# A change to a kernel

A Trainium2 kernel in Tile for eight cores. Each change is traced through the code before it is run; then its result is given, and at the end why.

## The inputs

From the reference program:

~~~python
D_MODEL = 2048
BATCH = 1
SEQ = 256
DEPTH = 1
CTX_LEN = 256
GRID_W = 64
MIX_WIDTH = D_MODEL
HYENA_WIDTH = MIX_WIDTH // 2
HYENA_GROUPS = 8
HYENA_PROJ = 3 * HYENA_WIDTH
FILTER_BANDS = 16
FILTER_EMB = 1 + 2 * FILTER_BANDS
FILTER_HIDDEN = 64
FILTER_TARGET = 1e-2
FILTER_FAST_PCT = 0.3
FILTER_SLOW_PCT = 1.5
GLA_HEADS = 8
GLA_DV = (MIX_WIDTH - HYENA_WIDTH) // GLA_HEADS
GLA_DK = GLA_DV // 2
GLA_QK = GLA_HEADS * GLA_DK
GLA_V = GLA_HEADS * GLA_DV
GLA_RANK = 16
GLA_GATE_TAU = 16.0
GLA_CHUNK = 64
GLA_STATE_COLS = GLA_QK + GLA_V + 2 * GLA_RANK
GLA_PROJ = GLA_STATE_COLS + GLA_QK + GLA_V
IN_WIDTH = HYENA_PROJ + GLA_PROJ
D_FF = 5632
NORM_EPS = 1e-6
kernel_name = 'hybrid_hyena_gla_dit_block'
~~~

The reference program's inputs, by name, type and shape, before any split over the cores:

~~~text
x: bfloat16 [1, 256, 2048]
c: bfloat16 [1, 2048]
ctx: bfloat16 [1, 256, 2048]
c_ctx: bfloat16 [2048]
w_mod: bfloat16 [1, 2048, 12288]
b_mod: bfloat16 [1, 12288]
g_attn: bfloat16 [1, 2048]
w_in: bfloat16 [1, 2048, 6176]
hy_conv: bfloat16 [1, 3, 3072]
hy_w1: bfloat16 [1, 33, 64]
hy_b1: bfloat16 [1, 64]
hy_freq: bfloat16 [1, 64]
hy_w2: bfloat16 [1, 64, 64]
hy_b2: bfloat16 [1, 64]
hy_w3: bfloat16 [1, 64, 2048]
hy_bias: bfloat16 [1, 1024]
hy_out_g: bfloat16 [1, 1024]
gla_wg_f: bfloat16 [1, 16, 512]
gla_bg_f: bfloat16 [1, 512]
gla_wg_b: bfloat16 [1, 16, 512]
gla_bg_b: bfloat16 [1, 512]
gla_out_g: bfloat16 [1, 128]
w_out: bfloat16 [1, 2048, 2048]
g_ffn: bfloat16 [1, 2048]
ffn_w_up: bfloat16 [1, 2048, 11264]
ffn_conv: bfloat16 [1, 3, 3, 5632]
ffn_w_down: bfloat16 [1, 5632, 2048]
g_final: bfloat16 [2048]
~~~

## The kernel

This version passes the check below. Parts that the changes do not touch are left out, as marked.

~~~python
import numpy as np
import ml_dtypes
import concourse.bass as bass
from concourse import mybir
from concourse.replica_groups import get_hbm_peer
BF = mybir.dt.bfloat16
F32 = mybir.dt.float32
U8 = mybir.dt.uint8
ACT = mybir.ActivationFunctionType
ALU = mybir.AluOpType
CORES = ("core_a", "core_b", "hbm")
SLICES = ("hbm", "core_a", "core_b")
GROUPS = [list(range(8))]
EPS = 1e-6
SIGMA = [4 * (r % 2) + r // 2 for r in range(8)]
PE_CONV = (2, 4, 5)
def input_shard_spec():
    last = lambda n, ax: (None,) * (n - 1) + (ax,)
    return {
        "x": last(3, "hbm"),
        "ctx": last(3, "hbm"),
        "w_in": (None, "hbm", None),
# ... lines 23 to 34 left out
    }
def _constants():
    bf = ml_dtypes.bfloat16
    n = np.arange(128)
    ident = np.eye(128)
# ... lines 40 to 43 left out
    ang = 2 * np.pi * j * (f + 0.5) / 512
    def tiles(a):
        return a.reshape(2, 128, 256).transpose(1, 0, 2).reshape(128, 512)
    dft = np.concatenate([tiles(np.cos(ang)), tiles(np.sin(ang)), tiles(np.cos(ang).T), tiles(np.sin(ang).T)], axis=1).astype(bf)
    mask = (n[:, None] <= n[None, :]).astype(np.uint8)
    mask = np.concatenate([mask, mask], axis=1)
# ... lines 50 to 69 left out
def kernel(tc, ins, outs):
# ... lines 71 to 75 left out
    c_mask = nc.inline_tensor(mask_np, name="c_mask")
# ... lines 77 to 79 left out
    V, S, G, P, SP = nc.vector, nc.scalar, nc.gpsimd, nc.tensor, nc.sync
    pid_s, pid_g, pid_v, pid_a = SP.partition_id(), G.partition_id(), V.partition_id(), S.partition_id()
    my_v = pid_v % 2
# ... lines 83 to 86 left out
    with tc.sbuf_pool(name="sb", bufs=1) as sb, tc.psum_pool(name="ps", bufs=4) as pp, tc.manual_schedule():
        BUFS = {"s16": 3, "s8": 7, "s4": 6, "t2": 6, "t1": 10, "tu": 6}
        def st(shape, dt=BF, name=None, tag=None):
            if tag is None:
                return sb.tile(shape, dt, name=name)
            return sb.tile(shape, dt, name=name, tag=tag, bufs=BUFS[tag])
        def bank(dt=F32, name="bank"):
            return pp.tile([128, 512 if dt == F32 else 1024], dt, name=name, tag="bank", bufs=4)
        def big(name):
            return pp.tile([128, 2, 512], F32, name=name, tag="big", bufs=2)
        def after(later, first):
            tc.add_manual_dep(later.ins, first.ins.name, mybir.DependencyInfo(mybir.DependencyClass.Sync, mybir.DependencyReason.DATA))
        queue = []
        def load(dst, src, depth=4, gate=None):
            d = SP.dma_start(out=dst, in_=src)
            if gate is not None:
                after(d, gate)
            if len(queue) >= depth:
                after(d, queue[-depth])
            queue.append(d)
            return d
        def flat(ap, p="p a b -> p (a b)"):
            return ap.rearrange(p)
        S.preload_act_table_set("silu_and_others")
        crow = st([32, 128], name="crow")
        S.dma_start(out=crow[0:16, :], in_=ins["c"].rearrange("a (k p) -> (a k) p", p=128))
        S.dma_start(out=crow[16:32, :], in_=ins["c_ctx"].rearrange("(k p) -> k p", p=128))
        csm = st([128, 256], name="csm")
        S.dma_start(out=csm[:], in_=c_small[:, :])
        ident, ones = csm[:, 0:128], csm[:, 128:256]
# ... lines 117 to 120 left out
        for dst, src in ((cin, cr), (xin, xr)):
# ... lines 122 to 124 left out
        wmod = ins["w_mod"].rearrange("a (k p) (s n) -> p (a k) s n", p=128, s=6)
        def load_mod(dst, sec, k0, k1, depth=4, gate=None):
            return load(dst, wmod[:, k0:k1, sec, bass.ds(slice_s, 256)], depth, gate)
        for s in (0, 1):
            load_mod(wm1[:, 0:8, s, :], s, 0, 8)
        cf = st([128, 129], F32, name="cf")
        G.dma_start(out=cf[:], in_=c_f32[:, :])
        identf, epst = cf[:, 0:128], cf[:, 128:129]
        bmod = st([1, 6, 256], name="bmod")
        G.dma_start(out=bmod[:], in_=ins["b_mod"].rearrange("a (s n) -> a s n", s=6)[:, :, bass.ds(slice_g, 256)])
        rowa = st([4, 128], name="rowa")
        G.dma_start(out=rowa[0:2, :], in_=ins["g_attn"].rearrange("a (j p) -> (a j) p", p=128))
        G.dma_start(out=rowa[2:4, :], in_=ins["g_ffn"].rearrange("a (j p) -> (a j) p", p=128))
# ... lines 138 to 141 left out
        wg = st([32, 128], name="wg")
# ... lines 143 to 151 left out
        sqv = st([128, 1024], name="sqv", tag="t2")
        def square(col, src, eng):
            if eng is S:
                return S.activation(sqj[:], src, ACT.Square, accum_out=ssq[:, col:col + 1])
            return V.scalar_tensor_tensor(sqv[:], src, 1.0, src, ALU.mult, ALU.mult, accum_out=ssq[:, col:col + 1])
# ... lines 157 to 169 left out
        with tc.collective(replica_groups=GROUPS, shared_outs=[modall[:], ssall[:]], sems=2) as cc:
# ... lines 171 to 174 left out
            zt = st([33, 256], F32, name="zt", tag="t1")
            G.dma_start(out=zt[:], in_=c_zt[:, :])
            w1b = st([33, 64], name="w1b")
            G.dma_start(out=w1b[:], in_=ins["hy_w1"].rearrange("a k n -> (a k) n"))
            fvec = st([64, 3], name="fvec")
            with nc.allow_non_contiguous_dma("64 element vectors"):
                for i, nm in enumerate(("hy_b1", "hy_freq", "hy_b2")):
                    G.dma_start(out=fvec[:, i:i + 1], in_=ins[nm].rearrange("a n -> n a"))
            w2b = st([64, 64], name="w2b")
            G.dma_start(out=w2b[:], in_=ins["hy_w2"].rearrange("a k n -> (a k) n"))
            w3b = st([64, 2, 128], name="w3b")
            w3r = ins["hy_w3"].rearrange("a k (s n) -> (a k) s n", s=2)
            G.dma_start(out=w3b[:], in_=w3r[:, :, bass.ds(pid_g * 128, 128)])
            prA = bank(BF)
            P.transpose(prA[:, 0:4], rowa[:], ident[0:4, 0:4])
            prm = st([128, 4], F32, name="prm")
            V.tensor_copy(prm[:], prA[:, 0:4])
            pm = bank(name="pm")
            def gemv(k0, k1):
                for k in range(k0, k1):
                    for b in range(4):
                        P.matmul(pm[:, 2 * b:2 * b + 2], lhsT=wm1[:, k, b // 2, (b % 2) * 128:(b % 2 + 1) * 128], rhs=sc[:, k:k + 17:16], start=(k == 0 and b == 0), stop=False, skip_group_check=True)
            gemv(0, 8)
            sst = st([128, 4], F32, name="sst")
            V.tensor_tensor(sst[:], ssall[:, 0, :], ssall[:, 1, :], ALU.add)
            rst = st([128, 4], F32, name="rst")
            S.activation(rst[:], sst[:], ACT.Ln, scale=1.0 / 2048, bias=epst)
            S.activation(rst[:], rst[:], ACT.Exp, scale=-0.5)
            def scale_rows(src, t, col):
                V.tensor_scalar(src[:, t, :], src[:, t, :], rst[:, col:col + 1], None, ALU.mult)
            def normalise(key, src, t, col, eng):
                pb = bank(BF)
                for k in range(8):
                    P.transpose(pb[:, k * 128:(k + 1) * 128], src[:, t, k * 128:(k + 1) * 128], ident)
                dst = xT[key][:, :, t * 128:(t + 1) * 128]
                if eng is S:
                    S.activation(dst, pb[:].rearrange("p (k n) -> p k n", k=8), ACT.Copy)
                else:
                    V.tensor_copy(dst, pb[:].rearrange("p (k n) -> p k n", k=8))
            scale_rows(cin, 0, 0)
            scale_rows(cin, 1, 1)
            gemv(8, 16)
            for b in range(4):
                P.matmul(pm[:, 2 * b:2 * b + 2], lhsT=bmod[:, b // 2, (b % 2) * 128:(b % 2 + 1) * 128], rhs=onesr[:, 0:2], start=False, stop=(b == 3), skip_group_check=True)
            V.tensor_copy(mine[:, :, 2:4], pm[:, 0:4].rearrange("p (j c) -> p j c", j=2))
            for j in range(2):
                last_mine = V.tensor_scalar(mine[:, j, 0:2], pm[:, 4 + 2 * j:6 + 2 * j], 1.0, prm[:, j:j + 1], ALU.add, ALU.mult)
            inc1 = cc.remote_dma_broadcast_einops(modall[:], flat(mine[:]), remote_sem=cc.sems[1], repeat="R p f -> S p R f")
            cc.wait_inc(cc.sems[1], inc1, acquire=[modall[:]])
            scale_rows(xin, 0, 2)
            scale_rows(xin, 1, 3)
            normalise("c", cin, 0, 0, S)
            normalise("c", cin, 1, 1, V)
            normalise("x", xin, 0, 2, S)
            normalise("x", xin, 1, 3, V)
            S.preload_act_table_set("silu_and_others")
        win = ins["w_in"].rearrange("a (k p) n -> p (a k) n", p=128)
        wA = st([128, 8, 416], name="wA", tag="s16")
        wQ = st([128, 8, 384], name="wQ")
        wH = st([128, 3, 8, 256], name="wH", tag="s16")
        def load_in(dst, col, step, width, gate=None, split=1):
            n = 8 // split
            for k in range(0, 8, n):
                src = win[:, k:k + n, bass.ds(q_s * step + col, width)] if step else win[:, k:k + n, col:col + width]
                load(dst[:, k:k + n, :], src, gate=gate)
        load_in(wA[:, :, 0:128], 3072, 128, 128)
        load_in(wA[:, :, 128:384], 3584, 256, 256, gate=last_mine, split=2)
# ... lines 242 to 247 left out
        dftr = c_dft[:, :].rearrange("p (a b c) -> p a b c", a=4, b=2)
        load(dft[:, 0:2], dftr[:, 0:2])
        load(dft[:, 2:4], dftr[:, 2:4])
        xsl = st([128, 2, 256], name="xsl")
        load(xsl[:], xr[:, :, bass.ds(q_s * 256, 256)])
        wO = st([128, 16, 256], name="wO", tag="s8")
        wor = ins["w_out"].rearrange("a (k p) n -> p (a k) n", p=128)
        for k in (8, 12, 0, 4):
            load(wO[:, k:k + 4, :], wor[:, k:k + 4, :])
        wm2 = {}
        for s in (2, 4, 3):
            wm2[s] = st([128, 16, 256], name="wm2_%d" % s, tag="s8")
            for k in range(0, 16, 4):
                load_mod(wm2[s][:, k:k + 4, :], s, k, k + 4)
        pcore = st([128, 768], name="pcore")
        G.dma_start(out=pcore[:], in_=c_pcore[bass.ds(pid_g, 1), :, :].rearrange("a p n -> p (a n)"))
        dec = pcore[:, 0:512].rearrange("p (t n) -> p t n", t=2)
        qsel, ksel = pcore[:, 512:640], pcore[:, 640:768]
        G.dma_start(out=wg[0:16, 0:64], in_=ins["gla_wg_f"].rearrange("a k n -> (a k) n"))
        G.dma_start(out=wg[16:32, 64:128], in_=ins["gla_wg_b"].rearrange("a k n -> (a k) n"))
        rowb = st([12, 128], name="rowb")
        G.dma_start(out=rowb[0:9, :], in_=ins["hy_conv"].rearrange("a k (s n) -> (a k s) n", s=3)[:, bass.ds(pid_g * 128, 128)])
        G.dma_start(out=rowb[9:10, :], in_=ins["hy_out_g"][:, :])
        G.dma_start(out=rowb[10:11, :], in_=ins["gla_out_g"][:, :])
        G.dma_start(out=rowb[11:12, 0:64], in_=ins["gla_bg_f"][:, :])
        G.dma_start(out=rowb[11:12, 64:128], in_=ins["gla_bg_b"][:, :])
        msel = st([128, 4, 8], F32, name="msel")
        V.tensor_copy(msel[:], modall[:].rearrange("p (q e) f -> p q e f", e=2)[:, :, bass.ds(my_v, 1), :].rearrange("p q e f -> p q (e f)"))
        for key, o in (("c", 1), ("x", 0)):
            for k in range(8):
                q, j = k // 2, k % 2
                V.tensor_scalar(xT[key][:, k, :], xT[key][:, k, :], msel[:, q, 4 * j + o:4 * j + o + 1], msel[:, q, 4 * j + 2 + o:4 * j + 3 + o], ALU.mult, ALU.add)
        cx, xx = xT["c"], xT["x"]
        w1f = st([33, 64], F32, name="w1f")
        V.tensor_copy(w1f[:], w1b[:])
        fv = st([64, 3], F32, name="fv")
        V.tensor_copy(fv[:], fvec[:])
        frq = st([64, 1], F32, name="frq")
        V.tensor_scalar(frq[:], fv[:, 1:2], float(1.0 / (2 * np.pi)), None, ALU.mult)
        w2f = st([64, 64], F32, name="w2f")
        V.tensor_copy(w2f[:], w2b[:])
        MAGIC = 12582912.0
        def sine(dst, src, bias):
            u = st([64, 256], F32, name="su", tag="t1")
            r = st([64, 256], F32, name="sr", tag="t1")
            V.tensor_scalar(u[:], src, bias, frq[:], ALU.add, ALU.mult)
            V.tensor_scalar(r[:], u[:], MAGIC, None, ALU.add)
            V.tensor_scalar(r[:], r[:], MAGIC, None, ALU.subtract)
            V.tensor_tensor(u[:], u[:], r[:], ALU.subtract)
            S.activation(dst, u[:], ACT.Sin, scale=6.283185)
        f1 = st([64, 256], F32, name="f1", tag="t1")
        f2 = st([64, 256], F32, name="f2", tag="t1")
        pf1 = bank()
        P.matmul(pf1[0:64, 0:256], lhsT=w1f[:], rhs=zt[:], start=True, stop=True)
        sine(f1[:], pf1[0:64, 0:256], fv[:, 0:1])
        pf2 = bank()
        P.matmul(pf2[0:64, 0:256], lhsT=w2f[:], rhs=f1[:], start=True, stop=True)
        sine(f2[:], pf2[0:64, 0:256], fv[:, 2:3])
        w3f = st([64, 256], F32, name="w3f", tag="t1")
        V.tensor_copy(w3f[:], flat(w3b[:]))
        S.preload_act_table_set("natural_log_exp_and_others")
        payA = st([128, 2, 224], name="payA")
        payB = st([128, 2, 160], name="payB")
        payQ = st([128, 512], name="payQ")
        payG = st([128, 256], name="payG")
        payH = st([128, 3, 256], name="payH")
        recA = st([128, 2, 224], name="recA")
        recB = st([128, 2, 160], name="recB")
        recQ = st([128, 512], name="recQ")
        recG = st([128, 256], name="recG")
        recH = [st([128, 256], name="recH%d" % s) for s in range(3)]
        yall = [st([128, 8, 256], name="yall%d" % i, tag="s4") for i in range(2)]
        ymine = st([128, 2, 256], name="ymine")
        mixer_outs = [recA, recB, recQ, recG] + recH + yall
        with tc.collective(replica_groups=GROUPS, shared_outs=[a[:] for a in mixer_outs], sems=9) as cc:
            def swap(dst, src, sem):
                for arm in tc.SwitchCoreId([mybir.EngineType.Pool]):
                    pr = get_hbm_peer(arm.pa)
                    cc.remote_dma(dst, src, remote_sem=cc.sems[sem], pid=pr.peer_pid, routing_id=pr.peer_routing_id, dma_engine_mask=pr.peer_dma_mask)
                cc.wait_inc(cc.sems[sem], 16, acquire=[dst])
            def gather(dst, src, sem):
                inc = cc.remote_dma_broadcast_einops(dst, src, remote_sem=cc.sems[sem], repeat="R p f -> S p R f")
                cc.wait_inc(cc.sems[sem], inc, acquire=[dst])
            mem = lambda ap, i: ap.rearrange("p t (m n) -> p t m n", m=2)[:, :, bass.ds(i, 1), :].rearrange("p t m n -> p t (m n)")
            pc_ = big("pctx")
            for k in range(8):
# ... lines 334 to 337 left out
            S.activation(payA[:, :, 192:224], pc_[:, :, 384:416], ACT.Copy)
            swap(recA[:], payA[:], 0)
            px_ = big("pxvr")
            for k in range(8):
                for t in range(2):
                    P.matmul(px_[:, t, 0:288], lhsT=xx[:, k, t * 128:(t + 1) * 128], rhs=wA[:, k, 128:416], start=(k == 0), stop=(k == 7))
            S.activation(payB[:, :, 0:128], mem(px_[:, :, 0:256], peer_a), ACT.Copy)
            S.activation(payB[:, :, 128:160], px_[:, :, 256:288], ACT.Copy)
            swap(recB[:], payB[:], 1)
            ckv = st([128, 2, 192], name="ckv")
            xv = st([128, 2, 128], name="xv")
            rs = st([128, 4, 32], name="rs")
            V.tensor_tensor(rs[:, 2:4, :], pc_[:, :, 384:416], recA[:, :, 192:224], ALU.add)
            V.tensor_tensor(ckv[:, :, 0:64], mem(pc_[:, :, 0:128], my_v), recA[:, :, 0:64], ALU.add)
            V.tensor_tensor(ckv[:, :, 64:192], mem(pc_[:, :, 128:384], my_v), recA[:, :, 64:192], ALU.add)
            V.tensor_tensor(rs[:, 0:2, :], px_[:, :, 256:288], recB[:, :, 128:160], ALU.add)
            V.tensor_tensor(xv[:], mem(px_[:, :, 0:256], my_v), recB[:, :, 0:128], ALU.add)
            p_q = bank()
            for i, lo in ((0, 0), (1, None)):
# ... lines 357 to 359 left out
            swap(recQ[:], payQ[:], 2)
            def pair_features(w):
                ph = bank()
                for m in range(2):
                    for k in range(8):
                        P.matmul(ph[:, m * 256:(m + 1) * 256], lhsT=w[:, k, m * 128:(m + 1) * 128], rhs=xx[:, k, :], start=(k == 0), stop=(k == 7))
                return ph
            def part(ph, i):
                return ph[:].rearrange("p (m n) -> p m n", m=2)[:, bass.ds(i, 1), :].rearrange("p m n -> p (m n)")
            p_g = pair_features(wQ[:, :, 128:384])
            S.activation(payG[:], part(p_g, peer_a), ACT.Copy)
# ... lines 371 to 390 left out
            cvs = {}
            def hyena_in(s):
                ph = pair_features(wH[:, s, :, :])
                S.activation(payH[:, s, :], part(ph, peer_a), ACT.Copy)
                swap(recH[s][:], payH[:, s, :], 4 + s)
                return ph
            def hyena_conv(s, ph):
                u = st([128, 256], F32, name="u%d" % s, tag="tu")
                V.tensor_tensor(u[:], part(ph, my_v), recH[s][:], ALU.add)
                t = st([128, 256], F32, name="cv%d" % s, tag="tu")
                S.activation(t[:], u[:], ACT.Copy, scale=tap(s, 1))
                V.scalar_tensor_tensor(t[:, 1:256], u[:, 0:255], tap(s, 0), t[:, 1:256], ALU.mult, ALU.add)
                V.scalar_tensor_tensor(t[:, 0:255], u[:, 1:256], tap(s, 2), t[:, 0:255], ALU.mult, ALU.add)
                cvs[s] = t
# ... lines 405 to 407 left out
            V.tensor_tensor(la[0:64, :], lmn[0:64, :], lab[0:64, :], ALU.subtract)
            V.tensor_tensor(la[64:128, 1:512], lab[64:128, 0:511], lmn[64:128, 0:511], ALU.subtract)
            A = st([128, 512], F32, name="A", tag="t2")
            V.tensor_tensor_scan(A[:], la[:], zer[:], 0.0, ALU.add, ALU.add)
            mp = st([128, 2], F32, name="mp")
            mn = st([128, 2], F32, name="mn")
# ... lines 414 to 419 left out
            V.tensor_scalar(rf[64:128, 1:2], A[64:128, 256:257], 1.0 / 16, None, ALU.mult)
            eq = st([128, 256], F32, name="eq", tag="t1")
            ek = st([128, 256], F32, name="ek", tag="t1")
            wc = st([128, 256], name="wc")
            for c in range(2):
                sl = slice(c * 128, (c + 1) * 128)
                S.activation(ek[:, sl], A[:, sl], ACT.Exp, scale=-1.0 / 16, bias=mp[:, c:c + 1])
                S.activation(eq[:, sl], A[:, sl], ACT.Exp, scale=1.0 / 16, bias=mn[:, c:c + 1])
            S.activation(wc[:], A[:, 256:512], ACT.Exp, scale=-1.0 / 16, bias=rf[:, 0:1])
            ph1 = hyena_in(1)
            pq2 = bank()
            P.matmul(pq2[:, 0:256], lhsT=qsel, rhs=payQ[:, 0:256], start=True, stop=False)
            P.matmul(pq2[:, 0:256], lhsT=qsel, rhs=recQ[:, 0:256], start=False, stop=True)
            P.matmul(pq2[:, 256:512], lhsT=ksel, rhs=payQ[:, 256:512], start=True, stop=False)
            P.matmul(pq2[:, 256:512], lhsT=ksel, rhs=recQ[:, 256:512], start=False, stop=True)
            qe = st([128, 256], name="qe")
            ke = st([128, 256], name="ke")
            V.tensor_tensor(ke[:], pq2[:, 256:512], ek[:], ALU.mult)
            V.tensor_tensor(qe[:], pq2[:, 0:256], eq[:], ALU.mult)
            ec = st([128, 4], F32, name="ec")
            bd = st([128, 3], F32, name="bd")
            V.tensor_scalar(bd[0:64, 0:1], A[0:64, 127:128], 1.0 / 16, None, ALU.mult)
            V.tensor_scalar(bd[64:128, 0:1], A[64:128, 128:129], 1.0 / 16, None, ALU.mult)
            V.tensor_tensor(bd[:, 1:2], bd[:, 0:1], mp[:, 0:1], ALU.subtract)
            V.tensor_tensor(bd[:, 2:3], mp[:, 1:2], bd[:, 0:1], ALU.subtract)
            V.tensor_copy(ec[0:64, 2:4], bd[0:64, 1:3])
            V.tensor_scalar(ec[64:128, 2:3], bd[64:128, 2:3], -1.0, None, ALU.mult)
            V.tensor_scalar(ec[64:128, 3:4], bd[64:128, 1:2], -1.0, None, ALU.mult)
            V.tensor_scalar(ec[:, 0:2], mp[:], rf[:, 1:2], None, ALU.subtract)
            S.activation(ec[:], ec[:], ACT.Exp)
            hyena_conv(2, ph2)
            ph0 = hyena_in(0)
# ... lines 452 to 455 left out
            for t in range(2):
                V.tensor_tensor(kw[:, t, :, :], pw[:, t * 128:(t + 1) * 128].rearrange("p (d c) -> p d c", d=2), ckv[:, t, 0:64].unsqueeze(1).to_broadcast([128, 2, 64]), ALU.mult)
            pke = bank(BF)
            for c in range(2):
                P.transpose(pke[:, c * 128:(c + 1) * 128], ke[:, c * 128:(c + 1) * 128], ident)
            keT = st([128, 2, 64], name="keT")
            for c in range(2):
# ... lines 463 to 467 left out
            for c in range(2):
                lo, hi = slice(c * 128, c * 128 + 64), slice(c * 128 + 64, (c + 1) * 128)
                al = slice(c * 128, (c + 1) * 128)
                F, B = slice(0, 64), slice(64, 128)
                P.matmul(psf[:, 0, hi], lhsT=ke[F, al], rhs=qe[F, hi], start=True, stop=True)
                P.matmul(psf[F, 0, lo], lhsT=ke[F, lo], rhs=qe[F, lo], start=True, stop=True)
                P.matmul(psf[B, 0, lo], lhsT=zb[F, :], rhs=qe[F, lo], start=True, stop=True)
                P.matmul(psf[:, 1, lo], lhsT=ke[B, al], rhs=qe[B, lo], start=True, stop=True)
                P.matmul(psf[B, 1, hi], lhsT=ke[B, hi], rhs=qe[B, hi], start=True, stop=True)
                P.matmul(psf[F, 1, hi], lhsT=zb[B, :], rhs=qe[B, hi], start=True, stop=True)
            mask = st([128, 2, 128], U8, name="mask")
            G.dma_start(out=mask[:], in_=c_mask[:, :].rearrange("p (c n) -> p c n", c=2))
            sco = st([128, 2, 128], name="sco")
            S.activation(sco[:], psf[:, 1, 0:256].rearrange("p (c n) -> p c n", c=2), ACT.Copy)
            V.copy_predicated(sco[:], mask[:], psf[:, 0, 0:256].rearrange("p (c n) -> p c n", c=2))
            pus = big("pstate")
            for t in range(2):
                P.matmul(pus[:, 0, 0:128], lhsT=kw[:, t, :, :].rearrange("p d c -> p (d c)"), rhs=ckv[:, t, 64:192], start=(t == 0), stop=(t == 1))
            for c in range(2):
                P.matmul(pus[c * 64:(c + 1) * 64, 1, 0:128], lhsT=keT[:, c, :], rhs=xv[:, c, :], start=True, stop=True)
            Tt = st([128, 2, 128], name="Tt")
            for c in range(2):
                S.activation(Tt[:, c, :], pus[:, 0, 0:128], ACT.Copy, scale=ec[:, c:c + 1])
            ut2 = st([128, 128], F32, name="ut2", tag="t1")
            V.tensor_scalar(ut2[:], pus[:, 1, 0:128], ec[:, 2:3], ec[:, 3:4], ALU.mult, ALU.mult)
            V.tensor_tensor(Tt[0:64, 1, :], ut2[0:64, :], Tt[0:64, 1, :], ALU.add)
            V.tensor_tensor(Tt[64:128, 0, :], ut2[64:128, :], Tt[64:128, 0, :], ALU.add)
            filt = st([128, 2, 256], F32, name="filt", tag="t2")
            hyb = st([1, 128], name="hyb")
            G.dma_start(out=hyb[:], in_=ins["hy_bias"][:, :])
            crw = st([9, 704], name="crw")
            G.dma_start(out=crw[:], in_=ins["ffn_conv"].rearrange("a h w n -> (a h w) n"))
            pf3 = bank()
            for t in range(2):
                P.matmul(pf3[:, t * 256:(t + 1) * 256], lhsT=f2[:, t * 128:(t + 1) * 128], rhs=w3f[:], start=True, stop=True)
            V.tensor_tensor(flat(filt[:]), pf3[:], flat(dec[:]), ALU.mult)
            V.tensor_tensor(filt[0:1, 0, 0:128], filt[0:1, 0, 0:128], hyb[:], ALU.add)
            hsd = st([128, 2, 2, 128], name="hsd", tag="t1")
            V.tensor_tensor(hsd[:, 0, :, :], filt[:, :, 0:128], filt[:, :, 128:256], ALU.add)
            V.tensor_tensor(hsd[:, 1, :, :], filt[:, :, 128:256], filt[:, :, 0:128], ALU.subtract)
            pk = bank()
            for ri in range(2):
# ... lines 510 to 515 left out
            for i in range(2):
                S.activation(ka[:, :, i, :], pkv[:, 0, :, :], ACT.Copy, scale=1.0 / 256)
                S.activation(kb[:, :, i, :], pkv[:, 1, :, :], ACT.Copy, scale=(1.0 if i == 0 else -1.0) / 256)
            pz = bank(BF)
            for t in range(2):
                P.transpose(pz[:, t * 128:(t + 1) * 128], zc[:, t * 128:(t + 1) * 128], ident)
            zT = st([128, 2, 128], name="zT")
            V.tensor_copy(zT[:], pz[:, 0:256].rearrange("p (t c) -> p t c", t=2))
            po = bank()
            for c in range(2):
                sl = slice(c * 128, (c + 1) * 128)
                P.matmul(po[:, sl], lhsT=xv[:, c, :], rhs=sco[:, c, :], start=True, stop=False)
                P.matmul(po[:, sl], lhsT=Tt[:, c, :], rhs=qe[:, sl], start=False, stop=True)
            gs = st([128, 256], F32, name="gs", tag="t1")
            eg = st([128, 256], F32, name="eg", tag="t1")
            V.tensor_tensor(gs[:], part(p_g, my_v), recG[:], ALU.add)
            S.activation(eg[:], gs[:], ACT.Exp, scale=-1.0)
            V.tensor_scalar(eg[:], eg[:], 1.0, None, ALU.add)
            V.reciprocal(eg[:], eg[:])
            V.tensor_tensor(gs[:], gs[:], eg[:], ALU.mult)
            def group_rstd(src, nm):
                sq = st([128, 256], name="sq" + nm, tag="t1")
                S.activation(sq[:], src, ACT.Square)
                pn = bank()
                P.matmul(pn[:, 0:256], lhsT=ones, rhs=sq[:], start=True, stop=True)
                r = st([128, 256], F32, name="r" + nm, tag="t1")
                S.activation(r[:], pn[:, 0:256], ACT.Ln, bias=epst)
                S.activation(r[:], r[:], ACT.Exp, scale=-0.5)
                return r
            ro = group_rstd(po[:, 0:256], "o")
            V.scalar_tensor_tensor(gs[:], po[:, 0:256], prm2[:, 10:11], gs[:], ALU.mult, ALU.mult)
            V.tensor_tensor(ymine[:, 1, :], gs[:], ro[:], ALU.mult)
            gather(yall[1][:], ymine[:, 1, :], 8)
            pZ = bank()
# ... lines 550 to 558 left out
            for r in range(2):
                V.tensor_tensor(yb[:, :, r, :], pZv[:, :, 1 - r, :], kb[:, :, r, :], ALU.mult)
            yf = st([128, 2, 2, 128], name="yf", tag="t1")
            V.tensor_tensor(yf[:], ya[:], yb[:], ALU.add)
            hyena_conv(0, ph0)
            py = bank()
            for f in range(2):
                for r in range(2):
                    P.matmul(py[:, 0:256], lhsT=yf[:, f, r, :], rhs=dft[:, 2 + r, f, :], start=(f == 0 and r == 0), stop=(f == 1 and r == 1))
            hy = st([128, 256], F32, name="hy", tag="t1")
            V.tensor_tensor(hy[:], py[:, 0:256], cvs[0][:], ALU.mult)
            rh = group_rstd(hy[:], "h")
            V.scalar_tensor_tensor(ymine[:, 0, :], hy[:], prm2[:, 9:10], rh[:], ALU.mult, ALU.mult)
            gather(yall[0][:], ymine[:, 0, :], 7)
            gfin = st([128, 256], name="gfin")
        load(gfin[:], ins["g_final"].rearrange("(a n) -> a n", a=1).to_broadcast([128, 256]))
        wup = ins["ffn_w_up"].rearrange("a (k p) (s n) -> p (a k) s n", p=128, s=2)
        wUA = st([128, 16, 2, 256], name="wUA", tag="s16")
        for s in range(2):
            for k in range(0, 16, 4):
                load(wUA[:, k:k + 4, s, :], wup[:, k:k + 4, s, bass.ds(pid_s * 704, 256)])
        wUB = []
        for h in range(2):
            w = st([128, 8, 2, 448], name="wUB%d" % h, tag="s16")
            for s in range(2):
                for k in range(0, 8, 4):
                    load(w[:, k:k + 4, s, :], wup[:, 8 * h + k:8 * h + k + 4, s, bass.ds(pid_s * 704 + 256, 448)])
            wUB.append(w)
            pm2 = bank(name="pm2")
            first = True
            for i, s in enumerate((2, 4, 3)):
                for k in range(16):
                    for j in range(2):
                        P.matmul(pm2[:, 2 * i + j:2 * i + j + 1], lhsT=wm2[s][:, k, j * 128:(j + 1) * 128], rhs=sc[:, k:k + 1], start=first, stop=False, skip_group_check=True)
                        first = False
            for i, s in enumerate((2, 4, 3)):
                for j in range(2):
                    P.matmul(pm2[:, 2 * i + j:2 * i + j + 1], lhsT=bmod[:, s, j * 128:(j + 1) * 128], rhs=onesr[:, 0:1], start=False, stop=(i == 2 and j == 1), skip_group_check=True)
            mod2 = st([128, 3, 2], F32, name="mod2")
            V.tensor_copy(mod2[:], pm2[:, 0:6].rearrange("p (s j) -> p s j", s=3))
            V.scalar_tensor_tensor(mod2[:, 1, :], mod2[:, 1, :], 1.0, prm[:, 2:4], ALU.add, ALU.mult)
            pxt = bank(BF)
            for j in range(2):
                for t in range(2):
                    P.transpose(pxt[:, j * 256 + t * 128:j * 256 + (t + 1) * 128], xsl[:, t, j * 128:(j + 1) * 128], ident)
            xsT = st([128, 2, 256], name="xsT")
            S.activation(xsT[:], pxt[:, 0:512].rearrange("p (j n) -> p j n", j=2), ACT.Copy)
# ... lines 606 to 623 left out
        with tc.collective(replica_groups=GROUPS, shared_outs=[hall[0][:], hall[1][:], ssa[:]], sems=3) as cc:
            incs = []
            pss = bank()
            for j in range(2):
                V.scalar_tensor_tensor(x1T[:, j, :], pO[j][:, 0:256], mod2[:, 0, j:j + 1], xsT[:, j, :], ALU.mult, ALU.add)
                V.tensor_scalar(hm[:, j, 0:256], x1T[:, j, :], mod2[:, 1, j:j + 1], None, ALU.mult)
                incs.append(cc.remote_dma_broadcast_einops(hall[j][:], hm[:, j, :], remote_sem=cc.sems[j], repeat="R p f -> S p R f"))
                S.activation(sq1[:, j, :], x1T[:, j, :], ACT.Square)
                P.matmul(pss[0:1, 0:256], lhsT=ones[:, 0:1], rhs=sq1[:, j, :], start=(j == 0), stop=(j == 1))
            V.tensor_scalar(ssm[:], pss[0:1, 0:256], 128.0, None, ALU.mult)
            incs.append(cc.remote_dma_broadcast_einops(ssa[:], ssm[:], remote_sem=cc.sems[2], repeat="R p f -> S (R p) f"))
            for i, dst in enumerate((hall[0], hall[1], ssa)):
                cc.wait_inc(cc.sems[i], incs[i], acquire=[dst[:]])
        wdn = ins["ffn_w_down"].rearrange("a r n -> (a r) n")
        wD = [st([128, 2, 2048], name="wD%d" % i, tag="s8") for i in range(3)]
        wGf = st([128, 16, 256], name="wGf", tag="s8")
        for i in range(6):
            m = 128 if i < 5 else 64
            load(wD[i // 2][0:m, i % 2, :], wdn[i * 128:i * 128 + m, :])
        for k in range(0, 16, 8):
            load_mod(wGf[:, k:k + 8, :], 5, k, k + 8)
        dg = st([128, 27, 128], name="dg", tag="s8")
        for n_, i in enumerate(PE_CONV):
            m = 128 if i < 5 else 64
            for t in range(9):
                V.tensor_scalar(dg[0:m, n_ * 9 + t, 0:m], ident[0:m, 0:m], cw[0:m, i, t:t + 1], None, ALU.mult)
        prs = bank()
        P.matmul(prs[:, 0:256], lhsT=onesf[:], rhs=ssa[:], start=True, stop=True)
        r2 = st([128, 256], F32, name="r2")
        S.activation(r2[:], prs[:, 0:256], ACT.Ln, bias=epst)
        S.activation(r2[:], r2[:], ACT.Exp, scale=-0.5)
        x1k = st([128, 2, 256], F32, name="x1k", tag="t2")
        px = bank()
        for t in range(2):
            for j in range(2):
                P.transpose(px[:, t * 256 + j * 128:t * 256 + (j + 1) * 128], x1T[:, j, t * 128:(t + 1) * 128], identf)
        S.activation(x1k[:], px[:].rearrange("p (t n) -> p t n", t=2), ACT.Copy)
        S.preload_act_table_set("silu_and_others")
        hid = []
        def up(i, sec, dst, m):
            n = 0
            for j in range(2):
                for R in range(8):
                    k = 2 * SIGMA[R] + j
                    if i < 2:
                        lhsT = wUA[:, k, sec, i * 128:(i + 1) * 128]
                    else:
                        lhsT = wUB[k // 8][:, k % 8, sec, (i - 2) * 128:(i - 2) * 128 + m]
                    P.matmul(dst, lhsT=lhsT, rhs=hall[j][:, R, 0:257], start=(n == 0), stop=(n == 15))
                    n += 1
        def up_tile(i):
            m = 128 if i < 5 else 64
            pa = bank()
            up(i, 0, pa[0:m, 0:257], m)
            pu = bank()
            up(i, 1, pu[0:m, 0:257], m)
            return pa, pu
        def evacuate(i, pa, pu):
            m = 128 if i < 5 else 64
            ab = sb.tile([128, 2], F32, name="ab", tag="ab", bufs=3)
            S.activation(ab[0:m, 0:1], pa[0:m, 256:257], ACT.Copy)
            S.activation(ab[0:m, 1:2], pu[0:m, 256:257], ACT.Copy)
            at = st([128, 256], F32, name="at", tag="tu")
            an = sb.tile([128, 4, 64], BF, name="an", tag="an", bufs=2)
            V.tensor_tensor(at[0:m, :], pa[0:m, 0:256], r2[0:m, :], ALU.mult)
            S.activation(an[0:m].rearrange("p r c -> p (r c)"), at[0:m, :], ACT.Identity, bias=ab[0:m, 0:1])
            ut = st([128, 256], F32, name="ut", tag="tu")
            V.tensor_tensor(ut[0:m, :], pu[0:m, 0:256], r2[0:m, :], ALU.mult)
            return ab, an, ut
        def conv_gate(i, ab, an, ut):
            m = 128 if i < 5 else 64
            sl_ = st([128, 256], F32, name="sl_", tag="tu")
# ... lines 696 to 787 left out
~~~

## The check

Each version is built for the chip and then run in the instruction-level simulator with its race detector on. The run must end, and the outputs must be finite and agree with the reference within bounds. A version can fail by a data race, a semaphore race, a deadlock, NaN or inf, wrong values, a read of memory that it has not written, or a refusal by the build. The simulator fills memory that was never written with NaN and refuses most reads of bytes that still belong to an earlier tile. Tile gives a tile its slot at its first write; tiles of one tag take their slots in the order in which the code first writes them, while other ready work may be reordered; a deadlock over slots is found when the kernel is built.

## Change 1, to the kernel above

~~~diff
--- before.py
+++ after.py
@@ -194,12 +194,48 @@
                 for k in range(k0, k1):
                     for b in range(4):
                         P.matmul(pm[:, 2 * b:2 * b + 2], lhsT=wm1[:, k, b // 2, (b % 2) * 128:(b % 2 + 1) * 128], rhs=sc[:, k:k + 17:16], start=(k == 0 and b == 0), stop=False, skip_group_check=True)
+            w1f = st([33, 64], F32, name="w1f")
+            G.tensor_copy(w1f[:], w1b[:])
+            fv = st([64, 3], F32, name="fv")
+            G.tensor_copy(fv[:], fvec[:])
+            frq = st([64, 1], F32, name="frq")
+            G.tensor_scalar(frq[:], fv[:, 1:2], float(1.0 / (2 * np.pi)), None, ALU.mult)
+            w2f = st([64, 64], F32, name="w2f")
+            G.tensor_copy(w2f[:], w2b[:])
+            w3f = st([64, 256], F32, name="w3f", tag="t1")
+            G.tensor_copy(w3f[:], flat(w3b[:]))
+            MAGIC = 12582912.0
+            def sine(dst, src, bias):
+                u = st([64, 256], F32, name="su", tag="t1")
+                r = st([64, 256], F32, name="sr", tag="t1")
+                G.tensor_scalar(u[:], src, bias, frq[:], ALU.add, ALU.mult)
+                G.tensor_scalar(r[:], u[:], MAGIC, None, ALU.add)
+                G.tensor_scalar(r[:], r[:], MAGIC, None, ALU.subtract)
+                G.tensor_tensor(u[:], u[:], r[:], ALU.subtract)
+                S.activation(dst, u[:], ACT.Sin, scale=6.283185)
+            f1 = st([64, 256], F32, name="f1", tag="t1")
+            f2 = st([64, 256], F32, name="f2", tag="t1")
+            pf1 = bank()
+            P.matmul(pf1[0:64, 0:256], lhsT=w1f[:], rhs=zt[:], start=True, stop=True)
             gemv(0, 8)
             sst = st([128, 4], F32, name="sst")
             V.tensor_tensor(sst[:], ssall[:, 0, :], ssall[:, 1, :], ALU.add)
             rst = st([128, 4], F32, name="rst")
             S.activation(rst[:], sst[:], ACT.Ln, scale=1.0 / 2048, bias=epst)
             S.activation(rst[:], rst[:], ACT.Exp, scale=-0.5)
+            rowb = st([12, 128], name="rowb")
+            S.dma_start(out=wg[0:16, 0:64], in_=ins["gla_wg_f"].rearrange("a k n -> (a k) n"))
+            S.dma_start(out=wg[16:32, 64:128], in_=ins["gla_wg_b"].rearrange("a k n -> (a k) n"))
+            S.dma_start(out=rowb[9:10, :], in_=ins["hy_out_g"][:, :])
+            S.dma_start(out=rowb[10:11, :], in_=ins["gla_out_g"][:, :])
+            S.dma_start(out=rowb[11:12, 0:64], in_=ins["gla_bg_f"][:, :])
+            S.dma_start(out=rowb[11:12, 64:128], in_=ins["gla_bg_b"][:, :])
+            hyb = st([1, 128], name="hyb")
+            S.dma_start(out=hyb[:], in_=ins["hy_bias"][:, :])
+            mask = st([128, 2, 128], U8, name="mask")
+            S.dma_start(out=mask[:], in_=c_mask[:, :].rearrange("p (c n) -> p c n", c=2))
+            crw = st([9, 704], name="crw")
+            S.dma_start(out=crw[:], in_=ins["ffn_conv"].rearrange("a h w n -> (a h w) n"))
             def scale_rows(src, t, col):
                 V.tensor_scalar(src[:, t, :], src[:, t, :], rst[:, col:col + 1], None, ALU.mult)
             def normalise(key, src, t, col, eng):
@@ -228,6 +264,7 @@
             normalise("x", xin, 0, 2, S)
             normalise("x", xin, 1, 3, V)
             S.preload_act_table_set("silu_and_others")
+            sine(f1[:], pf1[0:64, 0:256], fv[:, 0:1])
         win = ins["w_in"].rearrange("a (k p) n -> p (a k) n", p=128)
         wA = st([128, 8, 416], name="wA", tag="s16")
         wQ = st([128, 8, 384], name="wQ")
@@ -263,14 +300,7 @@
         G.dma_start(out=pcore[:], in_=c_pcore[bass.ds(pid_g, 1), :, :].rearrange("a p n -> p (a n)"))
         dec = pcore[:, 0:512].rearrange("p (t n) -> p t n", t=2)
         qsel, ksel = pcore[:, 512:640], pcore[:, 640:768]
-        G.dma_start(out=wg[0:16, 0:64], in_=ins["gla_wg_f"].rearrange("a k n -> (a k) n"))
-        G.dma_start(out=wg[16:32, 64:128], in_=ins["gla_wg_b"].rearrange("a k n -> (a k) n"))
-        rowb = st([12, 128], name="rowb")
         G.dma_start(out=rowb[0:9, :], in_=ins["hy_conv"].rearrange("a k (s n) -> (a k s) n", s=3)[:, bass.ds(pid_g * 128, 128)])
-        G.dma_start(out=rowb[9:10, :], in_=ins["hy_out_g"][:, :])
-        G.dma_start(out=rowb[10:11, :], in_=ins["gla_out_g"][:, :])
-        G.dma_start(out=rowb[11:12, 0:64], in_=ins["gla_bg_f"][:, :])
-        G.dma_start(out=rowb[11:12, 64:128], in_=ins["gla_bg_b"][:, :])
         msel = st([128, 4, 8], F32, name="msel")
         V.tensor_copy(msel[:], modall[:].rearrange("p (q e) f -> p q e f", e=2)[:, :, bass.ds(my_v, 1), :].rearrange("p q e f -> p q (e f)"))
         for key, o in (("c", 1), ("x", 0)):
@@ -278,34 +308,6 @@
                 q, j = k // 2, k % 2
                 V.tensor_scalar(xT[key][:, k, :], xT[key][:, k, :], msel[:, q, 4 * j + o:4 * j + o + 1], msel[:, q, 4 * j + 2 + o:4 * j + 3 + o], ALU.mult, ALU.add)
         cx, xx = xT["c"], xT["x"]
-        w1f = st([33, 64], F32, name="w1f")
-        V.tensor_copy(w1f[:], w1b[:])
-        fv = st([64, 3], F32, name="fv")
-        V.tensor_copy(fv[:], fvec[:])
-        frq = st([64, 1], F32, name="frq")
-        V.tensor_scalar(frq[:], fv[:, 1:2], float(1.0 / (2 * np.pi)), None, ALU.mult)
-        w2f = st([64, 64], F32, name="w2f")
-        V.tensor_copy(w2f[:], w2b[:])
-        MAGIC = 12582912.0
-        def sine(dst, src, bias):
-            u = st([64, 256], F32, name="su", tag="t1")
-            r = st([64, 256], F32, name="sr", tag="t1")
-            V.tensor_scalar(u[:], src, bias, frq[:], ALU.add, ALU.mult)
-            V.tensor_scalar(r[:], u[:], MAGIC, None, ALU.add)
-            V.tensor_scalar(r[:], r[:], MAGIC, None, ALU.subtract)
-            V.tensor_tensor(u[:], u[:], r[:], ALU.subtract)
-            S.activation(dst, u[:], ACT.Sin, scale=6.283185)
-        f1 = st([64, 256], F32, name="f1", tag="t1")
-        f2 = st([64, 256], F32, name="f2", tag="t1")
-        pf1 = bank()
-        P.matmul(pf1[0:64, 0:256], lhsT=w1f[:], rhs=zt[:], start=True, stop=True)
-        sine(f1[:], pf1[0:64, 0:256], fv[:, 0:1])
-        pf2 = bank()
-        P.matmul(pf2[0:64, 0:256], lhsT=w2f[:], rhs=f1[:], start=True, stop=True)
-        sine(f2[:], pf2[0:64, 0:256], fv[:, 2:3])
-        w3f = st([64, 256], F32, name="w3f", tag="t1")
-        V.tensor_copy(w3f[:], flat(w3b[:]))
-        S.preload_act_table_set("natural_log_exp_and_others")
         payA = st([128, 2, 224], name="payA")
         payB = st([128, 2, 160], name="payB")
         payQ = st([128, 512], name="payQ")
@@ -344,6 +346,10 @@
             S.activation(payB[:, :, 0:128], mem(px_[:, :, 0:256], peer_a), ACT.Copy)
             S.activation(payB[:, :, 128:160], px_[:, :, 256:288], ACT.Copy)
             swap(recB[:], payB[:], 1)
+            pf2 = bank()
+            P.matmul(pf2[0:64, 0:256], lhsT=w2f[:], rhs=f1[:], start=True, stop=True)
+            sine(f2[:], pf2[0:64, 0:256], fv[:, 2:3])
+            S.preload_act_table_set("natural_log_exp_and_others")
             ckv = st([128, 2, 192], name="ckv")
             xv = st([128, 2, 128], name="xv")
             rs = st([128, 4, 32], name="rs")
@@ -427,6 +433,15 @@
                 S.activation(eq[:, sl], A[:, sl], ACT.Exp, scale=1.0 / 16, bias=mn[:, c:c + 1])
             S.activation(wc[:], A[:, 256:512], ACT.Exp, scale=-1.0 / 16, bias=rf[:, 0:1])
             ph1 = hyena_in(1)
+            gs = st([128, 256], F32, name="gs")
+            eg = st([128, 256], F32, name="eg", tag="t1")
+            V.tensor_tensor(gs[:], part(p_g, my_v), recG[:], ALU.add)
+            S.activation(eg[:], gs[:], ACT.Abs)
+            S.activation(eg[:], eg[:], ACT.Exp, scale=-1.0)
+            S.activation(eg[:], eg[:], ACT.Ln, bias=1.0)
+            V.scalar_tensor_tensor(eg[:], gs[:], 0.0, eg[:], ALU.min, ALU.subtract)
+            S.activation(eg[:], eg[:], ACT.Exp)
+            V.tensor_tensor(gs[:], gs[:], eg[:], ALU.mult)
             pq2 = bank()
             P.matmul(pq2[:, 0:256], lhsT=qsel, rhs=payQ[:, 0:256], start=True, stop=False)
             P.matmul(pq2[:, 0:256], lhsT=qsel, rhs=recQ[:, 0:256], start=False, stop=True)
@@ -475,8 +490,6 @@
                 P.matmul(psf[:, 1, lo], lhsT=ke[B, al], rhs=qe[B, lo], start=True, stop=True)
                 P.matmul(psf[B, 1, hi], lhsT=ke[B, hi], rhs=qe[B, hi], start=True, stop=True)
                 P.matmul(psf[F, 1, hi], lhsT=zb[B, :], rhs=qe[B, hi], start=True, stop=True)
-            mask = st([128, 2, 128], U8, name="mask")
-            G.dma_start(out=mask[:], in_=c_mask[:, :].rearrange("p (c n) -> p c n", c=2))
             sco = st([128, 2, 128], name="sco")
             S.activation(sco[:], psf[:, 1, 0:256].rearrange("p (c n) -> p c n", c=2), ACT.Copy)
             V.copy_predicated(sco[:], mask[:], psf[:, 0, 0:256].rearrange("p (c n) -> p c n", c=2))
@@ -493,10 +506,6 @@
             V.tensor_tensor(Tt[0:64, 1, :], ut2[0:64, :], Tt[0:64, 1, :], ALU.add)
             V.tensor_tensor(Tt[64:128, 0, :], ut2[64:128, :], Tt[64:128, 0, :], ALU.add)
             filt = st([128, 2, 256], F32, name="filt", tag="t2")
-            hyb = st([1, 128], name="hyb")
-            G.dma_start(out=hyb[:], in_=ins["hy_bias"][:, :])
-            crw = st([9, 704], name="crw")
-            G.dma_start(out=crw[:], in_=ins["ffn_conv"].rearrange("a h w n -> (a h w) n"))
             pf3 = bank()
             for t in range(2):
                 P.matmul(pf3[:, t * 256:(t + 1) * 256], lhsT=f2[:, t * 128:(t + 1) * 128], rhs=w3f[:], start=True, stop=True)
@@ -526,13 +535,6 @@
                 sl = slice(c * 128, (c + 1) * 128)
                 P.matmul(po[:, sl], lhsT=xv[:, c, :], rhs=sco[:, c, :], start=True, stop=False)
                 P.matmul(po[:, sl], lhsT=Tt[:, c, :], rhs=qe[:, sl], start=False, stop=True)
-            gs = st([128, 256], F32, name="gs", tag="t1")
-            eg = st([128, 256], F32, name="eg", tag="t1")
-            V.tensor_tensor(gs[:], part(p_g, my_v), recG[:], ALU.add)
-            S.activation(eg[:], gs[:], ACT.Exp, scale=-1.0)
-            V.tensor_scalar(eg[:], eg[:], 1.0, None, ALU.add)
-            V.reciprocal(eg[:], eg[:])
-            V.tensor_tensor(gs[:], gs[:], eg[:], ALU.mult)
             def group_rstd(src, nm):
                 sq = st([128, 256], name="sq" + nm, tag="t1")
                 S.activation(sq[:], src, ACT.Square)
@@ -571,19 +573,19 @@
             V.scalar_tensor_tensor(ymine[:, 0, :], hy[:], prm2[:, 9:10], rh[:], ALU.mult, ALU.mult)
             gather(yall[0][:], ymine[:, 0, :], 7)
             gfin = st([128, 256], name="gfin")
-        load(gfin[:], ins["g_final"].rearrange("(a n) -> a n", a=1).to_broadcast([128, 256]))
-        wup = ins["ffn_w_up"].rearrange("a (k p) (s n) -> p (a k) s n", p=128, s=2)
-        wUA = st([128, 16, 2, 256], name="wUA", tag="s16")
-        for s in range(2):
-            for k in range(0, 16, 4):
-                load(wUA[:, k:k + 4, s, :], wup[:, k:k + 4, s, bass.ds(pid_s * 704, 256)])
-        wUB = []
-        for h in range(2):
-            w = st([128, 8, 2, 448], name="wUB%d" % h, tag="s16")
+            load(gfin[:], ins["g_final"].rearrange("(a n) -> a n", a=1).to_broadcast([128, 256]))
+            wup = ins["ffn_w_up"].rearrange("a (k p) (s n) -> p (a k) s n", p=128, s=2)
+            wUA = st([128, 16, 2, 256], name="wUA", tag="s16")
             for s in range(2):
-                for k in range(0, 8, 4):
-                    load(w[:, k:k + 4, s, :], wup[:, 8 * h + k:8 * h + k + 4, s, bass.ds(pid_s * 704 + 256, 448)])
-            wUB.append(w)
+                for k in range(0, 16, 4):
+                    load(wUA[:, k:k + 4, s, :], wup[:, k:k + 4, s, bass.ds(pid_s * 704, 256)])
+            wUB = []
+            for h in range(2):
+                w = st([128, 8, 2, 448], name="wUB%d" % h, tag="s16")
+                for s in range(2):
+                    for k in range(0, 8, 4):
+                        load(w[:, k:k + 4, s, :], wup[:, 8 * h + k:8 * h + k + 4, s, bass.ds(pid_s * 704 + 256, 448)])
+                wUB.append(w)
             pm2 = bank(name="pm2")
             first = True
             for i, s in enumerate((2, 4, 3)):
@@ -646,7 +648,7 @@
         for n_, i in enumerate(PE_CONV):
             m = 128 if i < 5 else 64
             for t in range(9):
-                V.tensor_scalar(dg[0:m, n_ * 9 + t, 0:m], ident[0:m, 0:m], cw[0:m, i, t:t + 1], None, ALU.mult)
+                G.tensor_scalar(dg[0:m, n_ * 9 + t, 0:m], ident[0:m, 0:m], cw[0:m, i, t:t + 1], None, ALU.mult)
         prs = bank()
         P.matmul(prs[:, 0:256], lhsT=onesf[:], rhs=ssa[:], start=True, stop=True)
         r2 = st([128, 256], F32, name="r2")
~~~

### Trace

1. The hunks, in the diff's order.
 - (a) `w1f`, `fv`, `frq`, `w2f`, `w3f`, `sine`, `f1`, `f2` and the `pf1` matmul move into the first collective, and the V operations become G. Tags `t1` and `bank` are touched.
 - (b) The loads of `wg`, `rowb` rows 9 to 11, `hyb`, `mask` and `crw` move to S.
 - (c) `sine(f1...)` follows the four `normalise` calls.
 - (d) The G loads and the old filter block go.
 - (e) `pf2`, the second `sine` and the Ln/Exp preload follow `swap(recB...)`.
 - (f) The gate moves after `hyena_in(1)`, with a new formula; `gs` loses its tag.
 - (g) The old `mask`, `hyb`, `crw` and gate lines go.
 - (h) The FFN up-weight loads are indented into the mixer collective.
 - (i) The `dg` multiplies move from V to G.

2. The copies in (a). `w1b`, `fvec`, `w2b` and `w3b` come from `G.dma_start` lines above the new block, so every source is written earlier under its own name. They are plain SBUF tiles of 33 or 64 partitions. `G.tensor_copy(w1f[:], w1b[:])` reads bf16 from SBUF and writes F32 to SBUF. `frq` takes `fv[:, 1:2]` and an immediate, both off PSUM. The semaphores between DMA and copy are generated from tile accesses, so nothing is lost here.

3. Does `pf1` have its inputs? `P.matmul(pf1[0:64, 0:256], lhsT=w1f[:], rhs=zt[:], ...)`: `w1f` is [33, 64], `zt` is [33, 256] loaded above, and the output is 64 partitions by 256 fp32, 1024 bytes of a 2 KiB bank. `pf1 = bank()` is a tile of `pp`, the pool opened by `tc.psum_pool`. So `pf1` lies in PSUM, and its shapes hold.

4. Does `pf1`, held longer, starve the four banks? First writes run `prA`, `pf1`, `pm`, then one `pb` per `normalise`. `prA` is released after the `prm` copy, and `pm` after the `mine` lines. At the first `pb`, `pf1` alone need be live. Even if the third `pb` were to take `pf1`'s slot, the release would come from the first G operation of `sine`, which needs only `pf1`, `fv` and `frq` and does not read any `pb`. No cycle appears among these lines.

5. What does `sine` do on its new engine? The call is `sine(f1[:], pf1[0:64, 0:256], fv[:, 0:1])`, so `src` is `pf1[0:64, 0:256]`. The first body line is `G.tensor_scalar(u[:], src, bias, frq[:], ALU.add, ALU.mult)`, and `G` is `nc.gpsimd`. Is a GpSimd read of PSUM legal? The Trainium skill's PSUM page gives GpSimd neither read nor write access, and says that an operation of that engine with a PSUM operand fails the back end's verifier. `u` is an SBUF tile, but `src` is not, and no copy to SBUF stands between the matmul and the read. Before the change this line was `V.tensor_scalar`, for which a PSUM input is allowed.
 The second call, `sine(f2[:], pf2[0:64, 0:256], fv[:, 2:3])`, has the same operand: `pf2 = bank()` is PSUM too. Both occur on every build, under no condition. The other three lines of `sine` use `u` and `r` only, in SBUF.

6. The S loads in (b). `rowb` is split: S writes partitions 9, 10 and 11 (two halves), G still writes rows 0 to 8. That makes 12 rows, none missing. `wg` exists already. `hyb`, `mask` and `crw` are each created before their DMA, and their later readers keep the names. None of these S loads uses a partition id, so no register of another engine is involved. The reader of `rowb` is in lines left out.

7. The table order in (c) and (e). `Sin` follows the `silu_and_others` preload as before, then the Ln/Exp preload comes after the second `sine`. Payload `ACT.Copy` operations lie between, and the Trainium skill counts copy as filler in every set. `w3f` is now written before `f1`, and its reader at `pf3` is unchanged.

8. The `t1` tag: printed first writes are now `zt`, `w3f`, `su`, `sr`, `f1`, `su`, `sr`, `f2`, where `w3f` formerly came eighth. Eight fit in ten slots even if none is released; the later total involves unprinted tiles, so it is not formed. `gs` leaving the tag lowers demand there at 1024 bytes per partition of new SBUF.

9. The gate in (f). With g = `gs`: `eg` becomes |g|, then exp(-|g|), then ln(1 + exp(-|g|)). The combined line gives min(g, 0) minus that, which is log sigmoid(g). For g = -2: 0.1269, then -2.1269, then exp 0.1192, which is sigmoid(-2). The product is silu, as in the old lines. `p_g` and `recG` are produced earlier, and `recG`'s printed use stays after the left-out lines holding its swap. `part(p_g, my_v)` is read by V from PSUM, one PSUM input, legal. `bias=1.0` is an immediate, a form the activation takes by the skill's account; how the builder lowers it is not shown.

10. The indentation in (h). In the printed text `pm2` stood at the depth of the `for h` body; after the change it stands in the `with` body, after the loop, so it runs once after both `wUB` tiles. One pass starts at `first = True` and covers all 3·16·2 products and the biases, so `mod2` is complete. The SP loads wait for `s16` slots freed by readers earlier in the code. The lines 606 to 623 that follow are left out.

11. The `dg` line in (i): 3·9 = 27 multiplies read `ident` (a slice of the SBUF tile `csm`) and write `dg`, an SBUF tile. `cw` is filled in left-out lines, so its memory cannot be stated from print. Nothing printed puts this site in PSUM, unlike step 5.

12. Weighing. The one certain fault is the PSUM operand on GpSimd in `sine`, met twice and independent of schedule. It is an operand that the hardware rules do not allow, so a build refusal is expected before any simulation. The slot and table questions are at most possible. The forecast is a refusal at `G.tensor_scalar(u[:], src, ...)`.

Verdict before the run: the build refuses it (chance of passing: 3 in 100).

### Result

The version was refused by the build.

~~~text
ValueError: I-337 (InstTensorScalarPtr): ins[0], tensor 'bank_197', is in PSUM, which the Pool engine (nc.gpsimd) cannot read or write, and the compiler refuses it. Issue this instruction on nc.vector or nc.scalar, or give it a tensor in SBUF
~~~

## Trying a fix

Step 5 of the trace found it. `ins[0]`, `bank_197`, is the `src` operand of `G.tensor_scalar(u[:], src, bias, frq[:], ALU.add, ALU.mult)` in `sine`, a `bank()` tile. Both calls share this line; the later `G` lines of `sine` take only SBUF tiles, so one engine name mends both.

~~~diff
--- before.py
+++ after.py
@@ -209,5 +209,5 @@
                 u = st([64, 256], F32, name="su", tag="t1")
                 r = st([64, 256], F32, name="sr", tag="t1")
-                G.tensor_scalar(u[:], src, bias, frq[:], ALU.add, ALU.mult)
+                V.tensor_scalar(u[:], src, bias, frq[:], ALU.add, ALU.mult)
                 G.tensor_scalar(r[:], u[:], MAGIC, None, ALU.add)
                 G.tensor_scalar(r[:], r[:], MAGIC, None, ALU.subtract)
~~~

VectorE may read `pf1` and `pf2`, and the result `u` lies in SBUF for the remaining GpSimd lines. The new risk is a slot cycle: the release of `pf1` now stands behind the V copies of `normalise`. The slots of `prA`, `pm` and the first `pb` suffice if free slots are taken, so this is unlikely. The immediate `bias=1.0`, the `dg` lines, whose `cw` is left out, and the SBUF total with `gs` untagged could still hide a second fault. Chance of passing: 68 in 100.

The patched version passed the check.

The check accepts the patched version, which was not run on a chip. The patch cures the fault and adds no wait for its own sake. It gives up one part of the change: the first operation of each `sine` call is back on VectorE, in code order behind the `normalise` copies for `pf1`. The slot cycle that the forecast feared did not arise. The other hunks passed together; none was tested alone.

## Why change 1 failed

The rule that decides the case is that GpSimd neither reads nor writes PSUM; the message and the Trainium skill's PSUM page both give it. Before the change the line ran on `V`, and VectorE may take one tensor input from PSUM; `src` is the only one here, as `bias` and `frq` lie in SBUF.

On a chip. The build refuses this version, so no program exists and nothing reaches a chip.

The trace in hindsight. Step 5 decided it: it followed `src` to a bank tile and met the PSUM ban. The count of eight `t1` writes, the 27 multiplies and the 1024 bytes of `gs` hold on recount. Steps 6, 9, 10 and 11 leaned on left-out lines or on what is not shown, and said so. The patched version keeps the moved gate, the S loads, the indentation and G on `dg`, so those doubts are settled for the check. Step 4 rested on a G operation releasing `pf1`; in the patched version a V operation does so, and the build still finds no deadlock.

To carry over. When an instruction is moved to GpSimd, trace every operand, including those passed as function arguments, back to its pool; a tile from a PSUM pool is refused. Leave an operation that reads or writes PSUM on VectorE or ScalarE, or have one of them copy the input to SBUF first. This rule does not stop an operation whose operands all lie in SBUF from moving.
